# A change to a kernel

A Trainium2 kernel in raw Bass. Each change is traced through the code before it is run; then its result is given, and at the end why.

## The inputs

From the reference program:

~~~python
D_MODEL = 1024
BATCH = 1
SEQ = 256
DEPTH = 1
EPS = 1e-6
CONV_WIDTH = 4
MIX_WIDTH = 2 * D_MODEL
ATT_HEAD_DIM = 64
ATT_WIDTH = MIX_WIDTH // 4
ATT_HEADS = ATT_WIDTH // ATT_HEAD_DIM
Q_BLOCK = 128
SSD_HEAD_DIM = 64
SSD_WIDTH = MIX_WIDTH // 2
SSD_HEADS = SSD_WIDTH // SSD_HEAD_DIM
SSD_GROUPS = 2
SSD_STATE = 128
SSD_CHUNK = 128
SSD_CONV_DIM = SSD_WIDTH + 2 * SSD_GROUPS * SSD_STATE
DT_MIN = 0.001
DT_MAX = 0.1
LRU_WIDTH = MIX_WIDTH // 4
LRU_BLOCKS = 8
LRU_BLOCK_DIM = LRU_WIDTH // LRU_BLOCKS
LRU_C = 8.0
IN_SIZES = (ATT_WIDTH, ATT_WIDTH, ATT_WIDTH, ATT_WIDTH, ATT_HEADS,
            SSD_WIDTH, SSD_CONV_DIM, SSD_HEADS,
            LRU_WIDTH, LRU_WIDTH)
D_IN = sum(IN_SIZES)
DEPTH_2 = 2
MIX_WIDTH_2 = D_MODEL // 2
RET_HEAD_DIM = 128
RET_HEADS = MIX_WIDTH_2 // RET_HEAD_DIM
RET_CHUNK = 128
ROPE_BASE = 10000.0
RWKV_HEAD_DIM = 64
RWKV_HEADS = MIX_WIDTH_2 // RWKV_HEAD_DIM
DECAY_LORA = 64
AAA_LORA = 64
GATE_LORA = 128
CONV_WIDTH_2 = 3
N_GROUPS = 4
def setup_inputs(seed=0):
    out = dict(first_inputs(seed))
    for name, value in second_inputs(seed + 1).items():
        if name != "x":
            out[name + "_2"] = value
    return out
def setup_inputs(seed=0):
    import zlib
    import numpy as np
    out = dict(_drawn_inputs(seed))
    spreads = {}
    factors = {'q_norm_g': 7.177,
     'k_norm_g': 8.0,
     'ssd_conv_b': 2.712,
     'lru_b_a': 8.0,
     'lru_b_x': 8.0,
     'norm1_g_2': 4.027,
     'norm2_g_2': 4.43,
     'final_norm_g_2': 25.321,
     'b_ada_2': 3.425,
     'b_gate_2': 8.0,
     'ret_gn_g_2': 31.384,
     'rwkv_w_lora_2': 2.986,
     'rwkv_k_k_2': 200.0,
     'rwkv_k_a_2': 5.444,
     'rwkv_gn_g_2': 200.0,
     'b_router_group_2': 31.305,
     'b_router_expert_2': 21.041,
     'rwkv_w0_2': 3.062}
    for name, (base, spread) in spreads.items():
        noise = np.random.default_rng([zlib.crc32(name.encode()), seed]).standard_normal(out[name].shape)
        drawn = base * np.exp(spread * noise) if base else spread * noise
        out[name] = jnp.asarray(drawn.astype(out[name].dtype))
    for name, factor in factors.items():
        out[name] = (out[name] * factor).astype(out[name].dtype)
    return out
~~~

## The kernel

This version passes the check below. Parts that the changes do not touch are left out, as marked.

~~~python
import itertools
import math
from collections import namedtuple
from contextlib import ExitStack
import numpy as np
import concourse.bass as bass
from concourse import mybir
F32 = mybir.dt.float32
I32 = mybir.dt.int32
ALU = mybir.AluOpType
ACT = mybir.ActivationFunctionType
AX = mybir.AxisListType
P = 128
S = 256
NT = S // P
D = 1024
ND = D // P
EPS = 1e-6
LAYERS = 2
A_H, A_D = 8, 64
A_W = A_H * A_D
N_A = A_W // P
X_H, X_D, X_G = 16, 64, 2
X_W = X_H * X_D
N_X = X_W // P
X_C = X_W + 2 * X_G * P
N_C = X_C // P
L_W = 512
N_L = L_W // P
TAPS = 4
# ... lines 31 to 38 left out
MW = 512
# ... lines 40 to 44 left out
N_E, N_G, FF = 32, 4, 512
E_G = N_E // N_G
N_F = FF // P
# ... lines 48 to 54 left out
SLOTS = 3
SLAB = 4096
CAP = 32
QUAD = P // CAP
# ... lines 59 to 107 left out
    at, out = 0, {}
# ... lines 109 to 112 left out
def chain(eng, sem, past=0):
# ... lines 114 to 121 left out
        self.nc, self.ctx, self.io = nc, ctx, io
        self.tensors = 0
    def sb(self, name, shape, dt=F32, ctx=None):
        self.tensors += 1
        return (ctx or self.ctx).enter_context(self.nc.sbuf_tensor(f"{name}_{self.tensors}", shape, dt))
    def const(self, name):
        at, n = self.columns[name]
        return self.consts[:, at:at + n]
# ... lines 130 to 135 left out
        for sem in reversed(sems):
# ... lines 137 to 146 left out
RING_SLABS = 11
# ... lines 148 to 152 left out
ROW_F, ROWS = 32, P
# ... lines 154 to 156 left out
    at = [COL_XBC + X_W, COL_XBC, COL_XBC + 512, COL_ZX, COL_ZX + 512, COL_Q, COL_Q + A_W, COL_XL,
          COL_Q + 2 * A_W, COL_Q + 3 * A_W, COL_ZL]
    return [w_in[:, :, a:a + 512] for a in at] + [w_out[:, 4 * r:4 * r + 4, :] for r in OUT_ROWS]
OUT_ROWS = (1, 2, 0, 3)
FIRST_TILES = [(-1, 0, ROW_F + A_H, None)]
# ... lines 162 to 165 left out
N_FIRST = len(FIRST_TILES)
FIRST_LAST = [max(t for t in range(N_FIRST) if FIRST_TILES[t][0] == s) for s in range(RING_SLABS)]
ADA_AT = (21, 25, 29, 33, 39)
ADA_STEPS = {t: [("sum", g)] for g, t in enumerate(ADA_AT)}
LATE_STEPS = [[] for _ in range(3 * ND)]
LATE_STEPS[1], LATE_STEPS[4] = [("sum", 5), ("rows", 0)], [("turn", 0)]
# ... lines 172 to 180 stand in the diff
    "z_silu gated squared summed ssd_ln ssd_rstd ssd_ready "
    "qk_squared qk_summed qk_ln qk_rstd qk_ready logits_done peak_done probs_done peak_chain scaled turned "
    "copied_left copied_right out_done out_copied z_att_silu att_ready "
    "lru_conv lru_exp lru_gates sigmoids rate_done tanh_done a_done square_done root_done lru_chain z_lru_silu lru_ready lru_pads "
# ... lines 185 to 195 left out
class First:
    def __init__(self, k, sem):
        self.k, self.nc, self.sem = k, k.nc, sem
        self.made = self.taken = self.rows = 0
    def slab(self, s, cols):
        n = SLAB // cols
        return self.k.ring[:, s % SLOTS, :].rearrange("p (k c) -> p k c", k=n)
    def wait_slab(self, pe, s):
        pe.wait_ge(self.sem.ring_loaded[s % SLOTS], 16 * (s // SLOTS + 1))
    def fill(self, pe, tiles):
        k, nc, sem = self.k, self.nc, self.sem
        while self.made < tiles * ND:
            t, j = self.made // ND, self.made % ND
            s, c, w, half = FIRST_TILES[t]
            if j == 0:
                if s < 0:
                    pe.wait_ge(sem.dtf_loaded, 16)
                elif FIRST_TILES[t - 1][0] != s:
                    self.wait_slab(pe, s)
                if t >= 2:
                    pe.wait_ge(sem.stored, t - 1)
            if t == 0:
                pe.wait_ge(sem.u_done, j + 1)
            slab = k.w_dtf if s < 0 else self.slab(s, 512)
            if half is None:
                ins = nc.tensor.matmul(k.ps[0:w, t % 2, 0:S], slab[:, j, c:c + w], k.u_in[:, j, :], start=j == 0, stop=j == ND - 1)
            else:
                ins = nc.tensor.matmul(k.ps[:, t % 2, 0:w], k.u_in[:, j, half * P:(half + 1) * P], slab[:, j, c:c + w],
                                       start=j == 0, stop=j == ND - 1)
            self.made += 1
            if j == ND - 1:
                ins.then_inc(sem.tile_done, 1)
                self.modulate(pe, ada_steps(t))
    def modulate(self, pe, steps):
        k, nc, sem = self.k, self.nc, self.sem
        for kind, g in steps:
            if kind == "turn":
                pe.wait_ge(sem.ada_stored, 1)
                for c in range(2):
                    ins = nc.tensor.transpose(k.ps[:, 7, 256 + c * P:256 + (c + 1) * P], k.ada_rows[:, c * P:(c + 1) * P], k.const("ident"))
                ins.then_inc(sem.mods_turned, 1)
            elif kind == "sum":
                pe.wait_ge(sem.ada_step, ND * (g + 1))
                if g == GROUPS_L:
                    pe.wait_ge(sem.mods_copied, 1)
# ... lines 241 to 244 left out
                ins.then_inc(sem.ada_summed, 1)
    def take_sums(self, act, steps):
        k, nc, sem = self.k, self.nc, self.sem
        for kind, g in steps:
            if kind == "rows":
                act.wait_ge(sem.ada_summed, GROUPS_L)
                nc.scalar.activation(k.ada_rows[:, :], k.ps[:, 7, 0:256], ACT.Copy).then_inc(sem.ada_stored, 1)
            elif kind == "turn":
                act.wait_ge(sem.mods_turned, 1)
                out, src = turned_mods(k, 0, k.ps[:, 7, 256:512])
                nc.scalar.activation(out, src, ACT.Copy).then_inc(sem.mods_copied, 1)
            elif kind == "keep":
                act.wait_ge(sem.ada_summed, ADA_FIRST)
                nc.scalar.activation(k.rest_t[:, :], k.ps[:, 7, 0:256], ACT.Copy)
    def scale(self, dve, rows):
        k, nc, sem = self.k, self.nc, self.sem
        while self.rows < rows:
# ... lines 262 to 265 left out
            if n == 0:
                dve.wait_ge(sem.c_done, 1)
            acc, w, c = k.ada_sum[:, g % 2, :], k.ada_ring[:, p % ADA_SLOTS, j % ADA_ROWS, :], k.c_silu[:, j:j + 1]
            if j:
                dve.wait_ge(sem.ada_step, n)
                ins = nc.vector.scalar_tensor_tensor(acc, w, c, acc, ALU.mult, ALU.add)
            else:
                if g >= 2:
                    dve.wait_ge(sem.ada_summed, g - 1)
                ins = nc.vector.tensor_scalar(acc, w, c, None, ALU.mult)
            ins.then_inc(sem.ada_step, 1)
            self.rows += 1
    def store(self, act, tiles):
        k, nc, sem = self.k, self.nc, self.sem
        while self.taken < tiles:
# ... lines 281 to 283 left out
            act.wait_ge(sem.tile_done, t + 1)
# ... lines 285 to 304 left out
            nc.scalar.activation(out, src, ACT.Copy).then_inc(sem.stored, 1)
            self.taken += 1
def first_loads(k, f, block):
    nc, io, sem = k.nc, k.io, f.sem
# ... lines 309 to 311 left out
    def _(sp):
        def pieces_behind(s):
            first = sum(ADA_BEHIND[:s])
            for p in range(first, first + ADA_BEHIND[s]):
                if p == 0:
                    sp.wait_ge(sem.tile_done, 8)
                if p >= ADA_SLOTS:
                    sp.wait_ge(sem.ada_step, ADA_ROWS * (p - ADA_SLOTS + 1))
                sp.dma_start(k.ada_ring[:, p % ADA_SLOTS, :, :], pieces[p]).then_inc(sem.ada_loaded[p % ADA_SLOTS], 16)
        def slab(s):
            if SLOTS <= s < RING_SLABS + SLOTS:
                sp.wait_ge(sem.tile_done, FIRST_LAST[s - SLOTS] + 1)
            elif s >= SLOTS:
                sp.wait_ge(sem.out_used, s - SLOTS - RING_SLABS + 1)
            n, c = slabs[s].shape[1:]
            sp.dma_start(k.ring[:, s % SLOTS, :].rearrange("p (k c) -> p k c", k=n), slabs[s]).then_inc(sem.ring_loaded[s % SLOTS], 16)
        x_tok = io["x"][0].rearrange("(t p) d -> p t d", p=P)
        sp.dma_start(k.consts[:, 0:P], io["constants"][:, 0:P]).then_inc(sem.ident_loaded, 16)
        for t, loaded in enumerate((sem.x0_loaded, sem.x1_loaded)):
            sp.dma_start(k.x_tok[:, t, :], x_tok[:, t, :]).then_inc(loaded, 16)
        slab(0)
# ... lines 333 to 344 stand in the diff
                slab(s)
                pieces_behind(s)
            if t == 17:
                for dst, src in f.later_loads:
                    sp.dma_start(dst, src).then_inc(sem.later_loaded, 16)
        for r in range(len(OUT_ROWS)):
            slab(RING_SLABS + r)
            pieces_behind(RING_SLABS + r)
# ... lines 353 to 384 stand in the diff
        nc.gpsimd.memset(k.eps[:, 1:2], 1e-5)
        nc.gpsimd.memset(k.eps[:, 2:3], 64e-5)
        nc.gpsimd.memset(k.ones[:, :], 1.0)
        nc.gpsimd.memset(k.picker[:, :], 0.0).then_inc(sem.picker_cleared, 1)
        pool.wait_ge(sem.picker_cleared, 1)
# ... lines 390 to 398 stand in the diff
        for name, a, n in (("group", 0, N_G), ("expert", N_G, N_E)):
# ... lines 400 to 406 stand in the diff
    of_token = lambda t: (sem.x0_loaded, sem.x1_loaded)[t]
    turned = lambda j: k.ps[:, min(j, 6), j // 7 * S:j // 7 * S + S]
# ... lines 409 to 417 stand in the diff
            ins = nc.scalar.activation(k.x_junk[:, t, :], k.x_tok[:, t, :], ACT.Square, accum_out=k.x_rstd[:, t:t + 1])
        ins.then_inc(sem.x_squared, 1)
        act.wait_ge(sem.x_squared, 1)
        act.wait_ge(sem.cleared, 1)
        nc.scalar.activation(k.x_rstd[:, :], k.x_rstd[:, :], ACT.Ln, bias=k.eps[:, 0:1], scale=1.0 / D).then_inc(sem.rstd_ln, 1)
        act.wait_ge(sem.rstd_ln, 1)
        nc.scalar.activation(k.x_rstd[:, :], k.x_rstd[:, :], ACT.Exp, scale=-0.5).then_inc(sem.rstd_done, 1)
        for j in range(4, ND):
            act.wait_ge(sem.raw_turned, min(j, ND - 2) + 1)
            nc.scalar.activation(k.x[:, j, :], turned(j), ACT.Copy).then_inc(sem.raw_right, 1)
# ... lines 428 to 435 stand in the diff
                ins = nc.tensor.transpose(turned(j)[:, t * P:(t + 1) * P], k.x_tok[:, t, j * P:(j + 1) * P], k.const("ident"))
                if t == NT - 1 and j != ND - 2:
                    ins.then_inc(sem.raw_turned, 1)
        pe.wait_ge(sem.gain_copied, 1)
        pe.wait_ge(sem.rstd_done, 1)
        for t in range(NT):
            ins = nc.tensor.matmul(rstd[:, t * P:(t + 1) * P], k.x_rstd[:, t:t + 1].broadcast_to([P, P]), k.const("ident"),
                                   start=True, stop=True)
        ins.then_inc(sem.rstd_spread, 1)
# ... lines 445 to 451 stand in the diff
            nc.vector.tensor_copy(k.x[:, j, :], turned(j)).then_inc(sem.raw_left, 1)
        dve.wait_ge(sem.rstd_spread, 1)
        for j in range(ND):
            dve.wait_ge(*((sem.raw_left, j + 1) if j < 4 else (sem.raw_right, j - 3)))
            nc.vector.scalar_tensor_tensor(k.u_in[:, j, :], k.x[:, j, :], gain[:, j:j + 1], rstd, ALU.mult, ALU.mult
                                           ).then_inc(sem.u_done, 1)
def rotation_tables(k, f, dve):
    nc, sem = k.nc, f.sem
    parts = [6.28125]
    parts.append(float(np.float32(round((2 * math.pi - parts[0]) * 2 ** 21) / 2 ** 21)))
    parts.append(2 * math.pi - parts[0] - parts[1])
# ... lines 463 to 469 stand in the diff
    for dst, quarter in ((k.sin, 0.0), (k.cos, 0.25)):
        step(nc.vector.tensor_scalar(turns[:, :], angle[:, :], 1 / (2 * math.pi), quarter, ALU.mult, ALU.add))
        step(nc.vector.tensor_scalar(turns[:, :], turns[:, :], magic, magic, ALU.add, ALU.subtract))
        src = angle
        for part in parts:
            step(nc.vector.scalar_tensor_tensor(dst[:, :], turns[:, :], -part, src[:, :], ALU.mult, ALU.add))
# ... lines 476 to 479 left out
def to_all(ap):
    return ap.rearrange("h s -> (h s)").rearrange("(o n) -> o n", o=1).broadcast_to([P, math.prod(ap.shape)])
def row_of(k, h, n=P):
    return k.const("ident")[0:ROWS, h:h + 1].broadcast_to([ROWS, n])
def ssd_inputs(k, f, block):
    nc, io, sem, cols = k.nc, k.io, f.sem, f.cols
    raw, xc, tok = k.xbc_raw, k.xc, k.tok
# ... lines 487 to 501 stand in the diff
        for h in range(X_H):
            ins = nc.tensor.matmul(k.ps[HALVES[h % 2], 2, 160 + h // 2:161 + h // 2], row_of(k, h, 64), k.row_p[0:ROWS, 4:5],
                                   start=True, stop=True)
        ins.then_inc(sem.dt_turned, 1)
        f.fill(pe, 10)
# ... lines 507 to 512 left out
            ins = nc.tensor.transpose(k.ps[:, 5, g * P:(g + 1) * P], xc[:, N_X + g, 0:P], k.const("ident"))
        ins.then_inc(sem.b_turned, 1)
        for b in range(2):
# ... lines 516 to 521 left out
            for t in range(NT):
                for i in range(4):
                    ins = nc.tensor.transpose(k.ps[:, head_bank(b, t), i * P:(i + 1) * P], xc[:, 4 * b + i, t * P:(t + 1) * P],
                                              k.const("ident"))
            ins.then_inc(sem.x_turned, 1)
    @block.scalar
    def _(act):
# ... lines 529 to 535 stand in the diff
        nc.scalar.activation(k.dec_rows[0:X_H, :], k.cs_rows[0:X_H, 0:P], ACT.Exp, bias=k.cs_rows[0:X_H, P - 1:P], scale=-1.0
                             ).then_inc(sem.dec_exp, 1)
        act.dma_start(io["sums"][:, :], k.cs_rows[0:X_H, :]).then_inc(sem.sums_saved, 16)
        for n, r in ((0, slice(0, P)), (P, slice(0, S))):
            act.dma_start(io["forget_sums"][:, n:n + r.stop], k.cs_rows[ROW_F:ROW_F + A_H, r]).then_inc(sem.sums_saved, 16)
# ... lines 541 to 549 left out
        act.wait_ge(sem.conv, TAPS * 4)
        nc.scalar.activation(xc[:, N_X:N_C, :], xc[:, N_X:N_C, :], ACT.Silu).then_inc(sem.silu, 1)
        act.wait_ge(sem.c_loaded, 16)
        nc.scalar.activation(k.c_silu[:, :], k.c_raw[:, :], ACT.Silu).then_inc(sem.c_done, 1)
        f.store(act, 11)
        act.wait_ge(sem.reduced, 1)
        for dst in (k.sin, k.cos):
            nc.scalar.activation(dst[:, :], dst[:, :], ACT.Sin)
        act.wait_ge(sem.conv, TAPS * 8)
        nc.scalar.activation(xc[:, 0:4, :], xc[:, 0:4, :], ACT.Silu).then_inc(sem.silu, 1)
        f.store(act, 14)
        act.wait_ge(sem.conv, TAPS * 12)
        nc.scalar.activation(xc[:, 4:N_X, :], xc[:, 4:N_X, :], ACT.Silu).then_inc(sem.silu, 1)
# ... lines 563 to 578 stand in the diff
        log1p_steps(nc, step, sp, e, w, w2)
        step(nc.vector.scalar_tensor_tensor(sp, y, 0.0, sp, ALU.max, ALU.add))
        step(nc.vector.tensor_scalar(e, sp, k.row_p[rows, 2:3], None, ALU.mult))
        for c in range(NT):
            r = slice(c * P, (c + 1) * P)
            nc.vector.tensor_tensor_scan(k.cs_rows[0:X_H, r], k.ones[0:X_H, 0:P], k.soft[0:X_H, 1, r], 0.0, ALU.mult, ALU.add)
# ... lines 585 to 588 left out
        step(nc.vector.tensor_scalar(rate, cols["lru_lambda"], -1.0, None, ALU.mult))
        nc.vector.scalar_tensor_tensor(k.lru_small[:, 1, :], rate, -1.0, rate, ALU.mult, ALU.min).then_inc(sem.lru_exp, 1)
        dve.wait_ge(sem.dec_exp, 1)
        nc.vector.tensor_tensor(k.dec_rows[0:X_H, :], k.dec_rows[0:X_H, :], k.sp_rows[0:X_H, 0:P], ALU.mult).then_inc(sem.dec_done, 1)
        rotation_tables(k, f, dve)
        def conv(first, i0, n0):
            for i in range(TAPS):
                for j in range(first, first + 4):
# ... lines 597 to 600 left out
                    else:
                        dve.wait_ge(sem.stored, i0 + j - first + 1)
                        ins = nc.vector.tensor_scalar(xc[:, j, :], raw[:, j, 0:S], weight, cols["ssd_b"][:, j:j + 1], ALU.mult, ALU.add)
                    ins.then_inc(sem.conv, 1)
        dve.wait_ge(sem.pads_cleared, 1)
# ... lines 606 to 622 left out
        for b in range(2):
            dve.wait_ge(sem.x_turned, b + 1)
            dve.wait_ge(sem.conv, TAPS * N_C)
# ... lines 626 to 630 left out
    nc, io, sem, cols = k.nc, k.io, f.sem, f.cols
# ... lines 632 to 743 left out
                ins = nc.vector.scalar_tensor_tensor(z[:, j, :], z[:, j, :], cols["ssd_g"][:, j:j + 1], rstd[:, g, :],
                                                     ALU.mult, ALU.mult)
# ... lines 746 to 750 left out
def attention(k, f, block):
    nc, sem, cols = k.nc, f.sem, f.cols
    q, kk, v, z, probs, probs_t = k.q, k.k_att, k.v, k.z_att, k.probs, k.probs_t
    flat = lambda t: t[:, :, :].rearrange("p j s -> p (j s)")
    mix = k.mix[:, 0:N_A, :]
# ... lines 756 to 794 left out
                    ins = nc.tensor.transpose(k.ps[:, 4 + i, b * P:(b + 1) * P], probs[:, j % 2, i, b * P:(b + 1) * P], k.const("ident"))
# ... lines 796 to 821 left out
        for n, src in enumerate((kk, q)):
# ... lines 823 to 846 left out
    def _(dve):
        step = chain(dve, sem.peak_chain)
        step(nc.vector.tensor_scalar(cols["q_norm"], cols["q_norm"], A_D ** -0.5, None, ALU.mult))
        for n, (t, gain) in enumerate(((kk, "k_norm"), (q, "q_norm"))):
# ... lines 851 to 853 left out
        for j in range(N_A + 2):
# ... lines 855 to 870 left out
            if j >= 2:
                dve.wait_ge(sem.out_done, j - 1)
                nc.vector.tensor_copy(mix[:, j - 2, :], k.ps[:, 6, 0:S]).then_inc(sem.out_copied, 1)
# ... lines 874 to 882 left out
def lru_taps(k, f, dve, i):
    nc, sem, cols = k.nc, f.sem, f.cols
    if i == 0:
        dve.wait_ge(sem.stored, T_V)
        dve.wait_ge(sem.lru_pads, 1)
    for j in range(N_L):
        weight = cols["lru_w"][:, i * N_L + j:i * N_L + j + 1]
        if i:
            dve.wait_ge(sem.lru_conv, (i - 1) * N_L + j + 1)
# ... lines 892 to 894 left out
            ins = nc.vector.tensor_scalar(k.lru_xc[:, j, :], k.lru_raw[:, j, 0:S], weight, cols["lru_b"][:, j:j + 1],
                                          ALU.mult, ALU.add)
        ins.then_inc(sem.lru_conv, 1)
def modulation_turned(k, f, pe):
    nc, sem = k.nc, f.sem
    pe.wait_ge(sem.later_loaded, 16 * f.n_later_loads)
    pe.wait_ge(sem.sigmoids, 4)
    for g, n in enumerate(f.layer_rows):
        ins = nc.tensor.transpose(k.ps[:, 1, g * P:g * P + n], k.layer_rows[0:n, g, :], k.const("ident")[0:n, 0:n])
    ins.then_inc(sem.layer_rows_turned, 1)
def modulation(k, f, dve):
    nc, sem = k.nc, f.sem
# ... lines 907 to 909 left out
        ins = nc.vector.tensor_copy(k.layer_cols[:, g * P:g * P + n], k.ps[:, 1, g * P:g * P + n])
    step(ins)
    for l, cols in enumerate(k.cols_2):
        nc.vector.tensor_scalar(k.keep[:, l, :], cols["mu"], -1.0, 1.0, ALU.mult, ALU.add)
    dve.wait_ge(sem.mods_copied, 1)
# ... lines 915 to 917 left out
    mod, cols = k.mod[:, l, :], k.cols_2[l]
# ... lines 919 to 921 left out
        ins = dve.scalar_tensor_tensor(scale, scale, 1.0, cols[name], ALU.add, ALU.mult)
# ... lines 923 to 933 left out
            step(dve.tensor_scalar(k.shift_sum[:, :], w[:, l, j, :], shift, None, ALU.mult))
    return dve.tensor_tensor(w[:, l, :, :], w[:, l, :, :], by_row(mod[:, 4 * ND:5 * ND], N_G + N_E), ALU.mult)
def lru_and_out(k, f, block):
# ... lines 937 to 966 stand in the diff
                    ins.then_inc(sem.x_summed, 1)
            if n < 3:
                ins.then_inc(sem.out_used, 1)
# ... lines 970 to 972 left out
    def _(act):
        f.store(act, N_FIRST)
        act.wait_ge(sem.stored, N_FIRST)
        nc.scalar.activation(z[:, :, :], z[:, :, :], ACT.Silu).then_inc(sem.z_lru_silu, 1)
        nc.scalar.activation(k.z_att[:, :, :], k.z_att[:, :, :], ACT.Silu).then_inc(sem.z_att_silu, 1)
        for n in range(2 * N_L):
            act.wait_ge(sem.lru_gates, n // 2 + 1)
            dst, b = ((r, "lru_b_a"), (gate, "lru_b_x"))[n // N_L]
# ... lines 981 to 994 left out
    def _(dve):
        step = chain(dve, sem.lru_chain)
        sp, e, w1, w2, rate = (k.lru_small[:, i, :] for i in range(5))
# ... lines 998 to 1003 left out
        dve.wait_ge(sem.out_copied, N_A)
        nc.vector.tensor_tensor(mix[:, 0:N_A, :], mix[:, 0:N_A, :], k.z_att[:, :, :], ALU.mult).then_inc(sem.att_ready, 1)
# ... lines 1006 to 1023 left out
        nc.vector.tensor_tensor(mix[:, N_A + N_X:, :], r[:, :, :], z[:, :, :], ALU.mult).then_inc(sem.lru_ready, 1)
# ... lines 1025 to 1033 left out
    def at(name, kb, shape, dt=F32):
        end[0] = max(end[0], kb + math.prod(shape) / 256)
        return k.nc.alloc_sbuf_tensor_at(name, [P, *shape], dt, offset=base + int(kb * 1024))
    k.u_in, k.mix = at("u", 0, [ND, S]), at("mix", 8, [MIX // P, S])
# ... lines 1038 to 1042 left out
    k.ada_rows, k.rows, k.cols = at("ada_rows", 57.5, [256]), at("rows", 58.5, [P]), at("cols", 59, [P])
    k.w_dtf, k.dtf = at("w_dtf", 59.5, [ND, ROW_F + A_H]), at("dt_and_f", 60.75, [S])
    k.sp_rows, k.cs_rows, k.dec_rows = at("softplus", 61.75, [S]), at("sums", 62.75, [S]), at("decay_rows", 63.75, [P])
    k.tok, k.neg_cs = at("by_token", 64.25, [5, 32]), at("neg_sums", 64.875, [2, 32])
    k.row_p, k.c_raw, k.d_pairs = at("row_params", 65.125, [8]), at("c", 65.1875, [ND]), at("d_pairs", 65.25, [N_X])
    k.x_rstd, k.lru_small = at("x_rstd", 65.3125, [NT]), at("lru_small", 65.375, [5, N_L])
    k.peak, k.total = at("peak", 65.5, [N_A, 2, 2]), at("total", 65.5625, [N_A, 2, 2])
    k.layer_rows, k.pos = at("layer_rows", 67.75, [LAYERS * 2, P]), at("positions", 117.25, [S], I32)
    k.angle, k.turns = at("angle", 118.25, [S]), at("turns", 119.25, [S])
    k.lru_w = at("lru_w", 69.75, [2, N_L, P])
# ... lines 1053 to 1070 left out
def first_block(k):
# ... lines 1072 to 1075 left out
    ring = [nc.alloc_semaphore(name=f"ring{i}_loaded") for i in range(SLOTS)]
# ... lines 1077 to 1090 left out
STEPS = QUAD * SLAB // 8
def expert_rows(io, l, g, part, first=0, count=4):
    rows = io[("w_exp_gate_2", "w_exp_up_2", "w_exp_down_2")[g % 3]][l, part, g // 3, :, first:first + count, :, :]
# ... lines 1094 to 1100 left out
N_IN = 11
N_MIX = N_IN + 9 + 2
# ... lines 1103 to 1140 left out
def turn(nc, k, out, src, half, by="ident_64"):
    return nc.tensor.matmul(out, src, k.const(by)[half, :], start=True, stop=True)
class Layer:
    def __init__(self, k, l, sems):
        self.k, self.l, self.nc = k, l, k.nc
        self.sem = sems
        self.past = Past(*(n * l for n in SIGNALS.values()))
        self.made = self.taken = 0
    def slab(self, i, cols):
        n = SLAB // cols if cols > 2 * P else ND
        return self.k.ring[:, (self.l * N_MIX + i) % SLOTS, 0:n * cols].rearrange("p (k c) -> p k c", k=n)
    def wait_slab(self, pe, i):
        n = self.l * N_MIX + i
        pe.wait_ge(self.k.mix_loaded[n % SLOTS], 16 * (n // SLOTS + 1))
# ... lines 1155 to 1159 left out
    def products(self, pe, upto):
        k, nc = self.k, self.nc
        while self.made < upto:
# ... lines 1163 to 1170 left out
            slab = self.slab(s, 2 * P if s == 0 else MW)
# ... lines 1172 to 1191 left out
    def fill(self, pe, place):
        self.products(pe, FILLS[place])
# ... lines 1194 to 1209 left out
def layer_params(k):
    io = k.io
    tile_rows = lambda ap: ap.rearrange("(r c) -> r c", c=P)
    where, loads, used = [], [], []
    for l in range(LAYERS):
        row = lambda name: tile_rows(io[name][l])
        parts = [("b_ada", 6 * ND, row("b_ada_2")), ("b_gate", 3 * ND, row("b_gate_2")),
# ... lines 1217 to 1223 left out
        at, place = 2 * P * l, {}
        for name, r, src in parts:
# ... lines 1226 to 1234 left out
def mix_load(k, sp, l, i):
    n, slab = l * N_MIX + i, mix_slabs_2(k, l)[i]
    kk, c = slab.shape[1:]
    dst = k.ring[:, n % SLOTS, 0:kk * c].rearrange("p (k c) -> p k c", k=kk)
    sp.dma_start(dst, slab).then_inc(k.mix_loaded[n % SLOTS], 16)
def layer_loads(k, y, block):
    l, sem, past, io = y.l, y.sem, y.past, k.io
    slabs = mix_slabs_2(k, l)
    @block.sync
    def _(sp):
# ... lines 1245 to 1263 left out
        def early(i):
# ... lines 1265 to 1283 left out
        for dst, src in ((k.wa_lora[0:64, :], io["rwkv_w_lora_2"][l]), (k.wa_lora[64:P, :], io["rwkv_a_lora_2"][l]),
                         (k.g_lora[:, :], io["rwkv_g_lora_2"][l])):
# ... lines 1286 to 1320 left out
    nc, sem, past = k.nc, y.sem, y.past
# ... lines 1322 to 1355 left out
def router_products(k, y, pe):
    sem = y.sem
    if y.l:
        pe.wait_ge(sem.shift_ready, 1)
    sums, rows = k.ps[:, 1, 0:N_G + N_E], k.ps[:, 1, 64:64 + 2 * ND]
    pe.matmul(sums, k.ones[:, 0:P], k.shift_sum[:, :], start=True, stop=True, skip_group_check=True).then_inc(sem.shift_done, 1)
    spread = k.spread_mod[:, :, :].rearrange("p (n j) c -> p n j c", n=2)
    at = k.columns["by_8"][0] + P - P // ND
    for j in range(ND):
        ins = pe.matmul(rows, k.consts[:, at - P // ND * j:at - P // ND * j + P], spread[:, :, j, :], start=False,
                        stop=j == ND - 1, skip_group_check=True)
# ... lines 1367 to 1372 left out
    sem = y.sem
# ... lines 1374 to 1380 left out
    sem = y.sem
# ... lines 1382 to 1395 left out
    sem = y.sem
# ... lines 1397 to 1401 left out
        ins = pe.matmul(k.ps[r, LATE_BANKS[g], 0:256], row_picker(k, ADA_FIRST - GROUPS_L + g), k.late_sum[g][:, i * 256:(i + 1) * 256],
                        start=True, stop=True)
    ins.then_inc(sem.ada_summed, 1)
def late_add(k, y, dve, g):
    sem = y.sem
# ... lines 1407 to 1411 left out
    for _ in range(n):
# ... lines 1413 to 1417 left out
    sem, past = y.sem, y.past
# ... lines 1419 to 1423 left out
    sem, past = y.sem, y.past
# ... lines 1425 to 1436 left out
    sem, past = y.sem, y.past
# ... lines 1438 to 1441 left out
        ins = pe.matmul(k.ps[:, 2, 0:S], k.const("mean_d"), k.h[:, j, :], start=n == 0, stop=n == 4)
    ins.then_inc(sem.mean_done, 1)
def rwkv_inputs(k, y, block):
    nc, sem, past, cols = k.nc, y.sem, y.past, k.cols_2[y.l]
# ... lines 1446 to 1558 left out
        at = chunks(cs[:, :, :])
# ... lines 1560 to 1605 left out
    nc, sem, past = k.nc, y.sem, y.past
# ... lines 1607 to 1874 left out
    nc, sem, past, cols = k.nc, y.sem, y.past, k.cols_2[y.l]
# ... lines 1876 to 1913 left out
def retention(k, y, block):
    nc, sem, past, cols = k.nc, y.sem, y.past, k.cols_2[y.l]
    rot, tmp, sc, p = k.rot, k.rot_tmp, k.ret_scores, k.p_ret
    rows, sq, rstd = tmp[:, 0:4, :], tmp[:, 4:8, :], rot[:, 0:4, :]
# ... lines 1918 to 1971 left out
    def _(dve):
# ... lines 1973 to 1989 left out
        at = k.columns["decay_0"][0]
# ... lines 1991 to 2011 left out
        def taps(i):
            for j in range(N_M):
                w = cols["conv_w"][:, i * N_M + j:i * N_M + j + 1]
                if i == 0:
                    ins = nc.vector.tensor_scalar(y_conv[:, j, :], k.conv_in[:, j, 0:S], w, None, ALU.mult)
                else:
                    ins = nc.vector.scalar_tensor_tensor(y_conv[:, j, :], k.conv_in[:, j, i:i + S], w,
                                                         y_conv[:, j, :], ALU.mult, ALU.add)
            step(ins)
# ... lines 2021 to 2026 left out
def merge(k, y, block):
    nc, sem, past, cols = k.nc, y.sem, y.past, k.cols_2[y.l]
    gates, merged = k.gates, k.merged
    mod = k.mod[:, y.l, :]
    ready = (sem.rwkv_ready, sem.conv_ready, sem.ret_ready)
    @block.tensor
    def _(pe):
        for n in range(3):
            for j in range(ND):
# ... lines 2036 to 2042 left out
                slab = y.slab(N_IN + 3 * n + j // 4, 512)
# ... lines 2044 to 2053 left out
            slab = y.slab(N_IN + 3 * n + 2, D)
# ... lines 2055 to 2074 left out
        for j in range(ND):
# ... lines 2076 to 2079 left out
            slab = y.slab(N_IN + 9 + j // 4, 512)
# ... lines 2081 to 2142 left out
    io, l, rest = k.io, y.l, y.sem.rest[y.l]
# ... lines 2144 to 2148 left out
        src = io["expert_weights"].rearrange("(o e) s -> o (e s)", o=1).broadcast_to([P, N_E * S])
# ... lines 2150 to 2160 left out
def rest_products(k, y, pe):
    nc, sem, past, rest = k.nc, y.sem, y.past, y.sem.rest[y.l]
    h2, gu = k.h2, k.rest_gu
    loaded = (rest.gate_loaded, rest.up_loaded, rest.down_loaded)
    with overflow(k, y, pe):
# ... lines 2166 to 2168 left out
            ins = nc.tensor.transpose(k.ps[:, 0, t * P:(t + 1) * P], k.rest[:, t, :], k.const("ident"))
# ... lines 2170 to 2176 left out
        with pe.Fori(0, N_E) as e:
            pe.wait_ge(rest.sums, e * 2 + 2)
            for n in range(2):
                pe.wait_ge(loaded[n], e * 32 + 32)
                slab = k.ring[:, n, :].rearrange("p (j c f) -> p j f c", j=ND, f=N_F)
# ... lines 2182 to 2188 left out
            slab = k.ring[:, 2, :].rearrange("p (b f j c) -> p b f j c", b=2, f=N_F, c=P)
# ... lines 2190 to 2203 left out
def rest_sums(k, y, dve):
    nc, rest = k.nc, y.sem.rest[y.l]
    h2, wide, gate, gu = k.h2, k.rest_wide, k.rest_gate, k.rest_gu
    shift, gain = k.row_mod[:, y.l, 0, :], k.row_mod[:, y.l, 1, :]
# ... lines 2208 to 2228 left out
def add_experts(k, y, block):
    nc, sem, past = k.nc, y.sem, y.past
    gain = k.mod[:, y.l, 5 * ND:6 * ND]
# ... lines 2232 to 2244 left out
    nc, sem, past = k.nc, y.sem, y.past
# ... lines 2246 to 2333 left out
        ins = dve.tensor_tensor(k.pick[:, q % 2, t, :, :], slot, number, ALU.is_equal)
    ins.then_inc(y.sem.picked, 1)
def router_rest(k, y, dve):
    nc, sem, past = k.nc, y.sem, y.past
# ... lines 2338 to 2357 left out
        ins = nc.vector.tensor_tensor(weight[:, t, :].rearrange("p (g e) -> p g e", g=N_G), by_place, in_group, ALU.mult)
# ... lines 2359 to 2362 left out
def experts(k, y, block):
    nc, sem, past, l = k.nc, y.sem, y.past, y.l
    rows, gu, gu_t, y_rows = k.gathered, k.gu, k.gu_t, k.y_rows
# ... lines 2366 to 2368 left out
    shift, gain = k.row_mod[:, l, 0, :], k.row_mod[:, l, 1, :]
    @block.tensor
    def _(pe):
# ... lines 2372 to 2386 left out
        def step_of_four(bank, left, half, at, j, last):
            rows = half[:, j * STEPS:(j + 1) * STEPS].rearrange("p (e c) -> p e c", e=QUAD)
# ... lines 2389 to 2401 left out
                ins = nc.tensor.transpose(k.ps[:, 2, t * P:(t + 1) * P], picks[:, q % 2, t, :], k.const("ident"))
            if l == 0 and q == LATE_TURN:
                for c in range(2):
                    ins = nc.tensor.transpose(k.ps[:, 2, 256 + c * P:256 + (c + 1) * P], k.rest_t[:, c * P:(c + 1) * P], k.const("ident"))
            ins.then_inc(sem.scatter_turned, 1)
        def scatter_rows(q, tiles):
            for j in tiles:
                if j % 4 == 0:
                    pe.wait_ge(sem.y_rows_stored, past.y_rows_stored + 2 * q + j // 4 + 1)
                ins = nc.tensor.matmul(k.ps[:, 4 + j // 2, j % 2 * S:(j % 2 + 1) * S], y_rows[:, j, :],
                                       scatter[:, q % 2, :], start=q == 0 and j % 2 == 0, stop=q == N_QUAD - 1,
                                       skip_group_check=True)
# ... lines 2414 to 2629 left out
SIGNALS = dict(
    squared=4, mean_done=1, ln_done=2, rstd_done=2, scaled=8, h_ready=8, lora_loaded=48, tile_done=40, shifted=14,
    stored=26, kept=14, squashed=2, wa_done=1, g_done=1, kk_sq=1, w_sig=1, a_sig=1, kk_sum=1, kk_done=1,
# ... lines 2633 to 2690 left out
def final_spread(k, y, pe):
    gain = k.cols_2[0]["final"]
# ... lines 2693 to 2702 left out
def finish(k, y, block):
# ... lines 2704 to 2707 left out
    def _(act):
# ... lines 2709 to 2715 left out
        nc.scalar.activation(k.final_rstd[:, :], k.final_rstd[:, :], ACT.Ln, bias=k.eps[:, 0:1], scale=1.0 / D).then_inc(sem.ln_done, 1)
        act.wait_ge(sem.ln_done, past.ln_done + 3)
        nc.scalar.activation(k.final_rstd[:, :], k.final_rstd[:, :], ACT.Exp, scale=-0.5).then_inc(sem.rstd_done, 1)
        act.wait_ge(sem.rstd_done, past.rstd_done + 3)
# ... lines 2720 to 2728 left out
    def _(dve):
# ... lines 2730 to 2737 left out
        dve.wait_ge(sem.rstd_done, past.rstd_done + 3)
# ... lines 2739 to 2743 left out
    def _(sp):
        for b in range(2):
            for t, copied in enumerate((sem.final_left, sem.final_right)):
# ... lines 2747 to 2772 left out
def kernel(**inputs):
    import concourse.bacc as bacc
    from concourse.bass_utils import run_bass_kernel_spmd
    nc = bacc.Bacc("TRN2", target_bir_lowering=False, num_devices=1, dynamic_dma_scratch_size=1024)
# ... lines 2777 to 2782 stand in the diff
    arrays["w_dtf"] = arrays["w_dtf"].reshape(P, ND * (ROW_F + A_H))
    a = arrays["w_ada_2"].reshape(LAYERS, P, ND // ADA_ROWS, ADA_ROWS, N_ADA // LAYERS, ADA_COLS)
    arrays["w_ada_2"] = np.ascontiguousarray(a.transpose(0, 4, 2, 1, 3, 5)).reshape(
# ... lines 2786 to 2794 left out
    io["sums"] = nc.dram_tensor("ssd_sums", (X_H, S), F32, kind="Internal").ap()
# ... lines 2796 to 2800 left out
~~~

## The check

Each version is built for the chip and then run in the instruction-level simulator with its race detector on. The run must end, and the outputs must be finite and agree with the reference within bounds. A version can fail by a data race, a semaphore race, a deadlock, NaN or inf, wrong values, a read of memory that it has not written, or a refusal by the build. The simulator fills memory that was never written with NaN and refuses most reads of bytes that still belong to an earlier tile.

## Change 1, to the kernel above

~~~diff
--- before.py
+++ after.py
@@ -172,9 +172,9 @@
 LATE_STEPS[14], LATE_STEPS[22] = [("sum", 6)], [("sum", 7), ("keep", 0)]
 ada_steps = lambda t: ADA_STEPS[t] if t in ADA_STEPS else []
 FIRST_SIGNALS = (
-    "x0_loaded x1_loaded ident_loaded consts_loaded dtf_loaded norm_loaded c_loaded rows_loaded small_loaded later_loaded "
-    "cleared picker_cleared rows_cleared pads_cleared x_squared rstd_ln rstd_done rstd_spread gain_turned gain_copied raw_turned raw_left raw_right u_done "
-    "c_done rows_turned rows_copied tile_done stored ada_step ada_summed ada_stored mods_turned mods_copied "
+    "x0_loaded x1_loaded ident_loaded consts_loaded dtf_loaded first_rows_loaded c_loaded pos_loaded small_loaded later_loaded "
+    "cleared picker_cleared pads_cleared x_squared rstd_ln rstd_done rstd_spread gain_turned gain_copied raw_turned raw_left raw_right u_done "
+    "c_done tile_done stored ada_step ada_summed ada_stored mods_turned mods_copied "
     "sp_neg sp_exp rate_exp sp_chain scans_done dec_exp dec_done dt_turned dt_copied ncs_done "
     "sums_saved sums_spread grow_done cb_done cb_copied b_turned b_copied conv silu x_turned x_copied scaled_x "
     "state_done state_copied off_done off_added floored forget_spread forget_masked exps_done masked y_done y_stored "
@@ -333,12 +333,6 @@
         slab(1)
         sp.dma_start(k.first_consts[:, :], io["first_constants"]).then_inc(sem.consts_loaded, 16)
         sp.dma_start(k.consts[:, P:], io["constants"][:, P:]).then_inc(sem.consts_loaded, 16)
-        sp.wait_ge(sem.rows_cleared, 1)
-        for dst, src in f.small_loads:
-            sp.dma_start(dst, src).then_inc(sem.small_loaded, 16)
-        for dst, src in f.row_loads:
-            sp.dma_start(dst, src).then_inc(sem.rows_loaded, 16)
-        sp.dma_start(k.pos[:, :], io["positions_2"][0].rearrange("(o s) -> o s", o=1).broadcast_to([P, S])).then_inc(sem.rows_loaded, 16)
         for t in range(N_FIRST):
             s = FIRST_TILES[t][0]
             if s >= 2 and FIRST_TILES[t - 1][0] != s:
@@ -353,32 +347,28 @@
         for i in range(N_EARLY):
             sp.wait_ge(sem.out_used, i + 2)
             mix_load(k, sp, 0, i)
+FIRST_ROWS_OF = [("norm", "norm_g", ND), ("ssd_w", "ssd_conv_w", TAPS * N_C), ("ssd_b", "ssd_conv_b", N_C), ("ssd_g", "ssd_norm_g", N_X),
+                 ("lru_w", "lru_conv_w", TAPS * N_L), ("lru_b", "lru_conv_b", N_L), ("lru_b_a", "lru_b_a", N_L),
+                 ("lru_b_x", "lru_b_x", N_L), ("lru_lambda", "lru_lambda", N_L), ("q_norm", "q_norm_g", 1), ("k_norm", "k_norm_g", 1)]
+def first_rows(arrays):
+    rows = [np.tile(arrays[name].reshape(r, -1), (1, P * r // arrays[name].size)) for _, name, r in FIRST_ROWS_OF]
+    heads = np.zeros((P, 5), np.float32)
+    heads[0:X_H, 0], heads[ROW_F:ROW_F + A_H, 0] = arrays["ssd_dt_bias"][0], arrays["forget_b"][0]
+    heads[0:32, 1], heads[32:64, 1], heads[:, 2] = 1.0, -1.0, 1.0
+    heads[0:X_H, 3], heads[0:X_H, 4] = arrays["ssd_a_log"][0], arrays["ssd_d"][0]
+    return np.concatenate(rows), heads
 def first_params(k, f, block):
     nc, io, sem = k.nc, k.io, f.sem
-    tile_rows = lambda ap: ap.rearrange("(r c) -> r c", c=P)
-    row = lambda name: tile_rows(io[name][0])
-    taps = lambda name: io[name][0].rearrange("i (r c) -> (i r) c", c=P)
-    parts = [("ssd_w", TAPS * N_C, taps("ssd_conv_w")), ("ssd_b", N_C, row("ssd_conv_b")), ("ssd_g", N_X, row("ssd_norm_g")),
-             ("lru_w", TAPS * N_L, taps("lru_conv_w")), ("lru_b", N_L, row("lru_conv_b")), ("lru_b_a", N_L, row("lru_b_a")),
-             ("lru_b_x", N_L, row("lru_b_x")), ("lru_lambda", N_L, row("lru_lambda")),
-             ("q_norm", 1, io["q_norm_g"]), ("k_norm", 1, io["k_norm_g"])]
-    at, cols, loads = ND, {"norm": k.cols[:, 0:ND]}, []
-    for name, r, src in parts:
+    at, cols = 0, {}
+    for name, _, r in FIRST_ROWS_OF:
         cols[name] = k.cols[:, at:at + r]
-        for c in range(0, P, src.shape[1]):
-            loads.append((k.rows[at:at + r, c:c + src.shape[1]], src))
         at += r
-    f.cols, f.n_rows, f.row_loads = cols, at, loads
+    f.cols, f.n_rows = cols, at
     of_layers, f.layer_rows = layer_params(k)
     @block.vector
     def _(dve):
-        nc.vector.memset(k.row_p[0:ROWS, 0:1], 0.0)
-        nc.vector.memset(k.row_p[0:32, 1:2], 1.0)
-        nc.vector.memset(k.row_p[32:64, 1:2], -1.0)
-        nc.vector.memset(k.row_p[0:ROWS, 2:3], 1.0)
-        nc.vector.memset(k.row_p[0:ROWS, 4:5], 0.0)
         nc.vector.memset(k.cs_rows[0:ROWS, :], 0.0)
-        nc.vector.memset(k.dec_rows[0:32, :], 0.0).then_inc(sem.rows_cleared, 1)
+        nc.vector.memset(k.dec_rows[0:32, :], 0.0)
     @block.gpsimd
     def _(pool):
         nc.gpsimd.memset(k.eps[:, 0:1], EPS)
@@ -390,9 +380,6 @@
         nc.gpsimd.memset(k.picker[:, 31:32], 1.0)
         nc.gpsimd.memset(k.lru_w[:, :, :, :], 0.0).then_inc(sem.cleared, 1)
         nc.gpsimd.memset(k.xbc_raw[:, :, 0:TAPS - 1], 0.0).then_inc(sem.pads_cleared, 1)
-    early = [(k.row_p[0:X_H, 0:1], "ssd_dt_bias"), (k.row_p[ROW_F:ROW_F + A_H, 0:1], "forget_b"),
-             (k.row_p[0:X_H, 3:4], "ssd_a_log"), (k.row_p[0:X_H, 4:5], "ssd_d")]
-    f.small_loads = [(dst, io[src][0].rearrange("(h o) -> h o", o=1)) for dst, src in early]
     later = [(k.lru_w[HALVES[h], n, :, h * 64:h * 64 + 64], io[name][0].rearrange("(j h) d e -> h d j e", h=2)[h])
              for n, name in enumerate(("lru_w_a", "lru_w_x")) for h in range(2)] + of_layers
     for l in range(LAYERS):
@@ -400,7 +387,7 @@
             later.append((k.w_router[:, l, :, a:a + n], io[f"w_router_{name}_2"].rearrange("l (k p) c -> l p k c", p=P)[l]))
             later.append((k.b_router[:, l, a:a + n], io[f"b_router_{name}_2"][l].rearrange("(o c) -> o c", o=1).broadcast_to([P, n])))
     f.later_loads = later
-    f.n_row_loads, f.n_later_loads = len(loads) + 1, len(later)
+    f.n_later_loads = len(later)
 def first_norm(k, f, block):
     nc, io, sem = k.nc, k.io, f.sem
     gain = k.cols[:, 0:ND]
@@ -409,9 +396,11 @@
     rstd = k.ps[:, 7, S:2 * S]
     @block.scalar
     def _(act):
-        act.dma_start(k.rows[0:ND, :], io["norm_g"][0].rearrange("(r c) -> r c", c=P)).then_inc(sem.norm_loaded, 16)
+        act.dma_start(k.rows[0:f.n_rows, :], io["first_rows"]).then_inc(sem.first_rows_loaded, 16)
+        act.dma_start(k.row_p[:, 0:5], io["first_heads"]).then_inc(sem.small_loaded, 16)
         act.dma_start(k.w_dtf[:, :, :], io["w_dtf"].rearrange("p (k c) -> p k c", k=ND)).then_inc(sem.dtf_loaded, 16)
         act.dma_start(k.c_raw[:, :], io["c_2"][0].rearrange("(p j) -> p j", j=ND)).then_inc(sem.c_loaded, 16)
+        act.dma_start(k.pos[:, :], io["positions_2"][0].rearrange("(o s) -> o s", o=1).broadcast_to([P, S])).then_inc(sem.pos_loaded, 16)
         nc.scalar.preload_act_table_set("natural_log_exp_and_others")
         for t in range(NT):
             act.wait_ge(of_token(t), 16)
@@ -428,8 +417,8 @@
     @block.tensor
     def _(pe):
         pe.wait_ge(sem.ident_loaded, 16)
-        pe.wait_ge(sem.norm_loaded, 16)
-        nc.tensor.transpose(k.ps[:, 7, 0:ND], k.rows[0:ND, :], k.const("ident")[0:ND, 0:ND]).then_inc(sem.gain_turned, 1)
+        pe.wait_ge(sem.first_rows_loaded, 16)
+        nc.tensor.transpose(k.ps[:, 7, 0:f.n_rows], k.rows[0:f.n_rows, :], k.const("ident")[0:f.n_rows, 0:f.n_rows]).then_inc(sem.gain_turned, 1)
         for t in range(NT):
             pe.wait_ge(of_token(t), 16)
             for j in range(ND):
@@ -445,7 +434,7 @@
     @block.vector
     def _(dve):
         dve.wait_ge(sem.gain_turned, 1)
-        nc.vector.tensor_copy(gain, k.ps[:, 7, 0:ND]).then_inc(sem.gain_copied, 1)
+        nc.vector.tensor_copy(k.cols[:, 0:f.n_rows], k.ps[:, 7, 0:f.n_rows]).then_inc(sem.gain_copied, 1)
         dve.wait_ge(sem.gain_copied, 1)
         for j in range(4):
             dve.wait_ge(sem.raw_turned, j + 1)
@@ -463,7 +452,7 @@
     magic = 1.5 * 2 ** 23
     angle, turns = k.angle, k.turns
     step = chain(dve, sem.pos_chain)
-    dve.wait_ge(sem.rows_loaded, 16 * f.n_row_loads)
+    dve.wait_ge(sem.pos_loaded, 16)
     step(nc.vector.tensor_copy(angle[:, :], k.pos[:, :]))
     dve.wait_ge(sem.consts_loaded, 32)
     step(nc.vector.tensor_scalar(angle[:, :], angle[:, :], k.const("inv_freq"), None, ALU.mult))
@@ -487,15 +476,10 @@
     head_bank = lambda b, t: 2 + 2 * b + t
     @block.tensor
     def _(pe):
-        f.fill(pe, 3)
-        n = f.n_rows
-        pe.wait_ge(sem.consts_loaded, 32)
-        pe.wait_ge(sem.rows_loaded, 16 * f.n_row_loads)
-        nc.tensor.transpose(k.ps[:, 2, 0:n], k.rows[0:n, :], k.const("ident")[0:n, 0:n]).then_inc(sem.rows_turned, 1)
         f.fill(pe, 8)
         pe.wait_ge(sem.scans_done, 1)
         pe.wait_ge(sem.dec_done, 1)
-        pe.wait_ge(sem.rows_copied, 1)
+        pe.wait_ge(sem.consts_loaded, 32)
         for i, src in enumerate((k.sp_rows[0:32, 0:P], k.sp_rows[0:32, P:S], k.dec_rows[0:32, :], k.cs_rows[0:32, 0:P],
                                  k.cs_rows[0:32, P:S])):
             nc.tensor.transpose(k.ps[:, 2, i * 32:(i + 1) * 32], src, k.const("ident")[0:32, 0:32])
@@ -529,7 +513,7 @@
         f.store(act, 1)
         act.wait_ge(sem.sp_neg, 1)
         nc.scalar.activation(k.soft[0:ROW_F + A_H, 1, :], k.soft[0:ROW_F + A_H, 1, :], ACT.Exp).then_inc(sem.sp_exp, 1)
-        act.wait_ge(sem.small_loaded, 64)
+        act.wait_ge(sem.small_loaded, 16)
         nc.scalar.activation(k.row_p[0:X_H, 3:4], k.row_p[0:X_H, 3:4], ACT.Exp).then_inc(sem.rate_exp, 1)
         f.store(act, 4)
         act.wait_ge(sem.scans_done, 1)
@@ -563,16 +547,13 @@
     @block.vector
     def _(dve):
         step = chain(dve, sem.sp_chain)
-        n = f.n_rows
         rows = slice(0, ROW_F + A_H)
         y, e, w, w2 = (k.soft[rows, i, :] for i in range(4))
         sp = k.sp_rows[rows, :]
-        dve.wait_ge(sem.small_loaded, 64)
+        dve.wait_ge(sem.small_loaded, 16)
         dve.wait_ge(sem.stored, 1)
         step(nc.vector.tensor_scalar(y, k.dtf[rows, :], k.row_p[rows, 0:1], k.row_p[rows, 1:2], ALU.add, ALU.mult))
         nc.vector.scalar_tensor_tensor(e, y, -1.0, y, ALU.mult, ALU.min).then_inc(sem.sp_neg, 1)
-        dve.wait_ge(sem.rows_turned, 1)
-        nc.vector.tensor_copy(k.cols[:, ND:n], k.ps[:, 2, ND:n]).then_inc(sem.rows_copied, 1)
         dve.wait_ge(sem.rate_exp, 1)
         step(nc.vector.tensor_scalar(k.row_p[0:X_H, 2:3], k.row_p[0:X_H, 3:4], -1.0, None, ALU.mult))
         dve.wait_ge(sem.sp_exp, 1)
@@ -937,30 +918,42 @@
     nc, io, sem, cols = k.nc, k.io, f.sem, f.cols
     r, gate, a, t, xc, z = k.lru_r, k.lru_gate, k.lru_a, k.lru_t, k.lru_xc, k.z_lru
     mix = k.mix
-    gate_bank = (0, 0, 1, 1, 2, 2, 0, 0)
+    gate_bank = (2, 2, 1, 1, 0, 0, 2, 2)
     gate_ps = lambda n: k.ps[:, gate_bank[n], n % 2 * S:n % 2 * S + S]
     @block.tensor
     def _(pe):
         pe.wait_ge(sem.lru_conv, TAPS * N_L)
         pe.wait_ge(sem.later_loaded, 16 * f.n_later_loads)
-        pe.wait_ge(sem.stored, N_FIRST)
+        ready = {0: (sem.ssd_ready, 1), 2: (sem.att_ready, 1), 3: (sem.lru_ready, 1)}
+        def out_row(n, j):
+            slab = f.slab(RING_SLABS + n, D)
+            for m in range(4):
+                ins = nc.tensor.matmul(k.ps[:, 3 + j // 2, j % 2 * S:(j % 2 + 1) * S], slab[:, m, j * P:(j + 1) * P],
+                                       mix[:, 4 * OUT_ROWS[n] + m, :], start=n == 0 and m == 0 and j % 2 == 0,
+                                       stop=n == 3 and m == 3, skip_group_check=True)
+            return ins
+        early = 2
         for n in range(2 * N_L):
+            if n in (2, 4):
+                pe.wait_ge(sem.stored, N_FIRST - 2 + n // 2)
             if n == 6:
+                f.wait_slab(pe, RING_SLABS)
+                pe.wait_ge(*ready[0])
+                pe.wait_ge(sem.out_copied, N_A)
+                for j in range(early):
+                    out_row(0, j)
                 pe.wait_ge(sem.sigmoids, 2)
             ins = nc.tensor.matmul(gate_ps(n), k.lru_w[:, n // N_L, n % N_L, :], xc[:, n % N_L, :], start=True, stop=True)
             if n % 2:
                 ins.then_inc(sem.lru_gates, 1)
-        pe.wait_ge(sem.out_copied, N_A)
-        ready = {0: (sem.ssd_ready, 1), 2: (sem.att_ready, 1), 3: (sem.lru_ready, 1)}
-        for n, row in enumerate(OUT_ROWS):
-            f.wait_slab(pe, RING_SLABS + n)
-            if n in ready:
+        for n in range(len(OUT_ROWS)):
+            if n:
+                f.wait_slab(pe, RING_SLABS + n)
+            if n > 1:
                 pe.wait_ge(*ready[n])
-            slab = f.slab(RING_SLABS + n, D)
             for j in range(ND):
-                for m in range(4):
-                    ins = nc.tensor.matmul(k.ps[:, 3 + j // 2, j % 2 * S:(j % 2 + 1) * S], slab[:, m, j * P:(j + 1) * P],
-                                           mix[:, 4 * row + m, :], start=n == 0 and m == 0 and j % 2 == 0, stop=n == 3 and m == 3, skip_group_check=True)
+                if n or j >= early:
+                    ins = out_row(n, j)
                 if n < 3:
                     f.modulate(pe, LATE_STEPS[n * ND + j])
                 if n == 3 and j % 2:
@@ -2777,6 +2770,7 @@
     arrays = {name: np.ascontiguousarray(inputs[name]) for name in INPUTS}
     for name, pieces in (("constants", constants()), ("first_constants", first_constants())):
         arrays[name] = np.concatenate(list(pieces.values()), axis=1)
+    arrays["first_rows"], arrays["first_heads"] = first_rows(arrays)
     w = arrays["w_in"].reshape(ND, P, D_IN).transpose(1, 0, 2)
     arrays["w_dtf"] = np.zeros((P, ND, ROW_F + A_H), np.float32)
     arrays["w_dtf"][:, :, 0:X_H], arrays["w_dtf"][:, :, ROW_F:] = w[:, :, COL_DT:COL_DT + X_H], w[:, :, COL_F:COL_F + A_H]
~~~

### Trace

1. The hunks in order.
   - The signal list drops `norm_loaded`, `rows_loaded`, `rows_cleared`, `rows_turned` and `rows_copied`, and gains `first_rows_loaded` and `pos_loaded`.
   - The sync queue loses its small, row and position loads.
   - `first_rows` packs parameters on the host. `first_params` loses five memsets of `row_p` and its load lists.
   - The ACT queue gains loads of `k.rows`, `k.row_p[:, 0:5]` and `k.pos`.
   - PE turns all rows at once into bank 7, and DVE copies them all to `k.cols`.
   - `ssd_inputs` loses the bank 2 transpose and its copy; `small_loaded` becomes 16.
   - `lru_and_out` gets new gate banks, split `stored` waits, and two early output tiles in bank 3.
   - The host adds arrays `first_rows` and `first_heads`.

2. Row count. `FIRST_ROWS_OF` gives 8 + 48 + 12 + 8 + 16 + 4 + 4 + 4 + 4 + 1 + 1 = 110, within the 128 columns of `k.cols`. `reshape(r, -1)` makes `ssd_conv_w` (48, 128), row i*12+r, the former `(i r)` order. `q_norm_g` holds 64 values, so `P * r // size` is 2 and the row is tiled twice, as the two former loads did. Every piece is 128 wide, so the concatenation is [110, 128] and matches `k.rows[0:f.n_rows, :]`.

3. `first_heads`. Columns 0 to 4 hold the bias (0:16 from dt, 32:40 from forget), the sign (+1 on 0:32, -1 on 32:64), 1.0, a_log on 0:16, and d on 0:16 with zeros elsewhere. These equal the old memsets plus loads, so PE's `row_p[0:ROWS, 4:5]` still reads no unwritten partition. Column 2 on 0:16 is later rewritten by DVE behind `rate_exp`.

4. Is `row_p` read before its load? DVE has `dve.wait_ge(sem.small_loaded, 16)` before its first use, and ACT has the same before the Exp on column 3. One DMA gives exactly 16. PE's read of column 4 follows `scans_done`, which DVE raises after that wait.

5. `rows_cleared` also ordered the memsets of `cs_rows` and `dec_rows`: it led through the sync queue and `small_loaded` back to DVE. What orders the later scan into `cs_rows` now? In DVE order the memsets precede the gain copy, which increments `gain_copied`, and DVE itself executes `dve.wait_ge(sem.gain_copied, 1)`. The Trainium skill gives VectorE a strict FIFO queue, so that copy's completion stands behind the memsets. ACT's Exp into `dec_rows` waits for `scans_done`, also later. The order survives by another path.

6. The wide transpose. Input `k.rows[0:110, :]` and identity [110, 110] give output [128, 110] in bank 7, columns 0:110. `rstd` occupies 256:512 of the same bank. PE waits for `gain_copied` before writing `rstd`, so DVE's read of bank 7 and that matmul do not meet. `turned(j)` ends in bank 6. The identity is covered by `ident_loaded`, the rows by `first_rows_loaded`.

7. Readers of `cols`. The DVE readers follow its own `gain_copied` wait. ACT's lru biases are read after `lru_gates`, from PE instructions later than PE's `gain_copied` wait. Dropping `rows_copied` leaves no printed reader uncovered. Whether omitted lines name a removed signal cannot be seen.

8. `f.n_rows` is set in `first_params` and used in `first_norm`. The call order is left out; the old `first_loads` already needed `f.small_loads` from `first_params`, which fits an early call.

9. `k.pos` now comes from the ACT queue, and DVE waits `pos_loaded` 16 with one DMA. The former wait before this load concerned only the DVE memsets, so an alias of those bytes at 117.25 KiB is no more exposed than before.

10. PE in `ssd_inputs`: `fill(3)` then `fill(8)` becomes `fill(8)`. Tile 6 needs `stored` 5, which ACT reaches after `scans_done`. DVE reaches `scans_done` from `stored` 1, `small_loaded`, `sp_exp` and `rate_exp`, with nothing from PE beyond tile 0. No cycle arises. `consts_loaded` 32 now stands before the five transposes; the fill needs no late constant.

11. Gate banks: n = 0,1 in bank 2; 2,3 in bank 1; 4,5 in bank 0; 6,7 in bank 2. The waits are `stored` N_FIRST-1 at n = 2 and N_FIRST at n = 4. Does bank 1 hold the second-last tile? Tile t uses `t % 2`, so N_FIRST must be odd. The table's tail is not printed. One dt tile plus an even number from each 512-column slab (four of 128, or two token halves) gives an odd total, such as 43: tile 41 in bank 1, stored at 42; tile 42 in bank 0, stored at 43. The waits then fit.

12. Bank 2 at n = 0 has no `stored` wait. Who could still read it? The printed attention writes banks 4+i and 6; the bank of the logits is left out. If they lie in 2 and 3, PE's transposes of `probs` come after DVE's reads of those logits, so PE has already passed the last reader. Nothing printed shows a late reader of bank 2, though this rests partly on unseen code.

13. Second use of bank 2 at n = 6: `sigmoids` 2 means ACT has finished n = 0 and 1. `modulation_turned` uses bank 1 after `sigmoids` 4, which covers n = 2,3, still in bank 1.

14. Early output: at n = 6, `wait_slab(11)`, `ssd_ready` and `out_copied` N_A precede `out_row(0, 0)` and `out_row(0, 1)` into bank 3. Row 1 reads `mix[:, 4:8]`, the ssd part. j = 0, m = 0 starts and clears bank 3; j = 1 finds clear bits and overwrites. The later loop skips j < 2 for n = 0, so each tile is made once. Banks 4 to 6 start at j = 2, 4, 6.

15. Does that wait close a cycle? `ssd_ready` and `out_copied` belong to the functions before this one on DVE. Slab 11 waits `FIRST_LAST[8] + 1` tiles, all made before. The ada pieces ahead of it need `ada_step`; sums 0 to 4 belong to tiles up to 39, so DVE has run 40 steps by then. The exact counts are left out. Slab 14 waits `out_used` 1, raised after n = 0, j = 7.

16. Stale `ins`: at n = 0, j = 0 and 1 `ins` is the last gate, but it is used only at n = 3 or after j = 7, where it is fresh. `n > 1` keeps the att and lru waits; n = 1 had none of its own.

17. Weighing: every replaced order has a printed line behind it. The riskiest new access is the gate write into bank 2 without a `stored` wait, closed on reuse by `pe.wait_ge(sem.sigmoids, 2)` and at first use by PE's place behind attention, with unseen parts. The forecast is a pass; a PSUM race there would be the likeliest failure.

Verdict before the run: it passes the check (chance of passing: 84 in 100).

### Result

The version passed the check. It also gave the right result on a Trainium2 chip.

## Why change 1 passed

A near version deadlocked:

~~~text
DeadlockException: Deadlock detected!
simulate(): machine quiescent with 52 timeline(s) still parked — deadlock:
  core 0 I-1790: parked on SemWait { wait: SyncWait { sync_type: semaphore, id: 131, ant_name: Some("ada_stored"), wait_mode: sem_ge_imm, wait_value: Some(1), wait_reg: None }, receive_overhead_ns: 29 }
  core 0 I-1944: parked on SemWait { wait: SyncWait { sync_type: semaphore, id: 130, ant_name: Some("ada_summed"), wait_mode: sem_ge_imm, wait_value: Some(6), wait_reg: None }, receive_overhead_ns: 8 }
[cut]
~~~

From that version to this one:

~~~diff
--- before.py
+++ after.py
@@ -952,6 +952,7 @@
             if n > 1:
                 pe.wait_ge(*ready[n])
-            for j in range(0 if n else early, ND):
-                ins = out_row(n, j)
+            for j in range(ND):
+                if n or j >= early:
+                    ins = out_row(n, j)
                 if n < 3:
                     f.modulate(pe, LATE_STEPS[n * ND + j])
~~~

The easiest place to break was the output loop. Tiles j = 0 and 1 of row 0 are now made early, before gate n = 6, so the later loop has nothing to multiply there. Those trips still carry work: `f.modulate(pe, LATE_STEPS[n * ND + j])`. `LATE_STEPS[1]` is `[("sum", 5), ("rows", 0)]`, so trip n = 0, j = 1 gives PE's sixth sum.

The passing version keeps `for j in range(ND):` and guards only the matmuls with `if n or j >= early:`, so modulate runs on all eight trips.

The near version started at `early` = 2 for n = 0 and never issued `("sum", 5)`. The five sums from `ADA_AT` leave `ada_summed` short of 6. In `take_sums`, ACT waits `act.wait_ge(sem.ada_summed, GROUPS_L)` before it raises `ada_stored`. `LATE_STEPS[4]` makes PE wait `pe.wait_ge(sem.ada_stored, 1)`. The message shows both: `ada_summed` parked at 6, `ada_stored` parked at 1. It prints no engine names. Of the printed lines only PE's waits for `ada_stored`; the wait for 6 fits ACT's line, or DVE's `dve.wait_ge(sem.ada_summed, g - 1)` at g = 7, and both lack the same sixth sum.

The deciding rule is the code's own: a wait needs its increment issued. The sum's `mods_copied` wait applies only when `g == GROUPS_L`. That value is not printed, but it cannot be 5: sum 5 would then wait for the turn that PE issues only at `LATE_STEPS[4]`, and the passing version would hang. Sum 5 is free of that wait, and the 6 in the message fits `GROUPS_L`.

The trace in hindsight. No step decided it: the forecast was right, but the trace never followed the modulation calls of the two skipped tiles. Step 14 checked the waits, the start flags and that each tile is made once, step 15 stopped at sums 0 to 4, and step 16 looked only at `ins` and the `n > 1` waits.

Step 17 is false: "every replaced order has a printed line behind it". Step 12 had no printed line for the first use of bank 2, and step 11 took an odd N_FIRST from an unprinted table.

Steps 8, 11, 12 and 15 rested partly on left-out lines or guesses. The simulator pass settles that no race or deadlock was found there; the correct chip run shows a right result only, and proves no general order on the chip.

To carry over. When loop trips are moved earlier or skipped, list every other call in the body of those trips, and check that each semaphore increment they issue still reaches the count its waiters need.
